# A change to a kernel

A Trainium2 kernel in Tile for eight cores. Each change is traced through the code before it is run; then its result is given, and at the end why.

## The inputs

From the reference program:

~~~python
D_MODEL = 1024
BATCH = 1
SEQ = 1024
DEPTH = 1
HEAD_DIM = 64
ATTN_HEADS_PER_GROUP = 8
DILATED_GROUPS = ((128, 1), (512, 4), (2048, 16))
N_GROUPS = 3
ATTN_WIDTH = ATTN_HEADS_PER_GROUP * HEAD_DIM
N_ATTN_HEADS = N_GROUPS * ATTN_HEADS_PER_GROUP
QBLOCK = 128
N_BUCKETS = 32
MAX_DISTANCE = 2048
RWKV_HEADS = 8
RWKV_HEAD_SIZE = 64
RWKV_WIDTH = RWKV_HEADS * RWKV_HEAD_SIZE
DECAY_LORA = 64
AAA_LORA = 64
GN_EPS = 64e-5
RMS_EPS = 1e-6
QKV_COLS = 3 * N_GROUPS * ATTN_WIDTH
OFF_ATTN_GATE = QKV_COLS
OFF_RWKV = OFF_ATTN_GATE + ATTN_WIDTH
RWKV_SHIFT_COLS = 3 * RWKV_WIDTH + DECAY_LORA + AAA_LORA
OFF_RWKV_GATE = OFF_RWKV + RWKV_SHIFT_COLS
OFF_MERGE = OFF_RWKV_GATE + RWKV_WIDTH
IN_COLS = OFF_MERGE + 2 * D_MODEL
kernel_name = "hybrid_dilated_attn_rwkv7_gated_merge"
_drawn_inputs = setup_float32
def setup_float32(seed: int = 0) -> dict:
    key = jax.random.key(0)
    ks = jax.random.split(key, 20)
    f32 = jnp.float32
    nrm = lambda k, shape: jax.random.normal(k, shape, f32)
    L = DEPTH
    return {
        "x": nrm(ks[0], (BATCH, SEQ, D_MODEL)),
        "pre_norm_gain": 1.0 + 0.05 * nrm(ks[1], (L, D_MODEL)),
        "w_in": nrm(ks[2], (L, D_MODEL, IN_COLS)) * D_MODEL ** -0.5,
        "rel_bias": 0.5 * nrm(ks[3], (N_BUCKETS, N_ATTN_HEADS)),
        "rwkv_shift_mix": jax.random.uniform(ks[4], (L, RWKV_SHIFT_COLS), f32),
        "rwkv_w0": jax.random.uniform(ks[5], (L, RWKV_WIDTH), f32, -6.0, 1.0),
        "rwkv_w_up": nrm(ks[6], (L, DECAY_LORA, RWKV_WIDTH)) * 0.5 * DECAY_LORA ** -0.5,
        "rwkv_a0": 0.5 * nrm(ks[7], (L, RWKV_WIDTH)),
        "rwkv_a_up": nrm(ks[8], (L, AAA_LORA, RWKV_WIDTH)) * 0.5 * AAA_LORA ** -0.5,
        "rwkv_k_k": 0.85 + 0.05 * nrm(ks[9], (L, RWKV_WIDTH)),
        "rwkv_k_a": 1.0 + 0.05 * nrm(ks[10], (L, RWKV_WIDTH)),
        "rwkv_r_k": 0.1 * nrm(ks[11], (L, RWKV_HEADS, RWKV_HEAD_SIZE)),
        "rwkv_ln_w": 1.0 + 0.05 * nrm(ks[12], (L, RWKV_WIDTH)),
        "rwkv_ln_b": 0.01 * nrm(ks[13], (L, RWKV_WIDTH)),
        "w_up_attn": nrm(ks[14], (L, ATTN_WIDTH, D_MODEL)) * ATTN_WIDTH ** -0.5,
        "w_up_rwkv": nrm(ks[15], (L, RWKV_WIDTH, D_MODEL)) * RWKV_WIDTH ** -0.5,
        "w_out": nrm(ks[16], (L, D_MODEL, D_MODEL)) * D_MODEL ** -0.5,
        "post_norm_gain": 1.0 + 0.05 * nrm(ks[17], (L, D_MODEL)),
    }
def setup_float32(seed=0):
    import zlib
    import numpy as np
    out = dict(_drawn_inputs(seed))
    spreads = {}
    factors = {'rwkv_w_up': 3.391, 'rwkv_ln_b': 8.0}
    for name, (base, spread) in spreads.items():
        noise = np.random.default_rng([zlib.crc32(name.encode()), seed]).standard_normal(out[name].shape)
        drawn = base * np.exp(spread * noise) if base else spread * noise
        out[name] = __import__('jax').numpy.asarray(drawn.astype(out[name].dtype))
    for name, factor in factors.items():
        out[name] = (out[name] * factor).astype(out[name].dtype)
    return out
def setup_inputs():
    return {k: jnp.asarray(v).astype(jnp.bfloat16) for k, v in setup_float32(0).items()}
~~~

## The kernel

This version passes the check below. Parts that the changes do not touch are left out, as marked.

~~~python
import math
from collections import deque
from contextlib import ExitStack
import ml_dtypes
import numpy as np
import concourse.bass as bass
from concourse import mybir
from concourse.kernels.custom_comms import mesh
from concourse.libnrt import PhysicalAddress, logical_to_physical_core_id
from concourse.replica_groups import get_dma_mask_from_physical
AF = mybir.ActivationFunctionType
ALU = mybir.AluOpType
AX = mybir.AxisListType
BF = mybir.dt.bfloat16
F32 = mybir.dt.float32
RG = [list(range(8))]
CORES = ("core_a", "core_b", "hbm")
T = 1024
QKV = 4608
OFF_GATE = 4608
OFF_RWKV = 5120
OFF_RGATE = 6784
OFF_MERGE = 7296
DIL = (1, 4, 16)
NEG = -1e30
# ... lines 26 to 40 left out
def _bucket(dist):
    d = np.maximum(np.asarray(dist), 0)
    ratio = np.log(np.maximum(d, 1).astype(np.float32) / 16) / np.float32(math.log(2048 / 16))
    large = np.minimum(16 + (ratio * 16).astype(np.int32), 31)
    return np.where(d < 16, d, large).astype(np.int32)
def _constants():
    eye = np.eye(128, dtype=np.float32)
# ... lines 48 to 50 left out
    mask_t = np.tile(np.concatenate([strict, incl], axis=1), (2, 1))
    mask_p = np.tile(strict.T, (2, 1))
    eye2 = np.tile(np.eye(64, dtype=np.float32), (2, 1))
    cen = np.tile(np.eye(64, dtype=np.float32) - 1.0 / 64, (2, 1))
# ... lines 55 to 81 left out
def kernel(tc, ins, outs):
    nc = tc.nc
    cst_np, hot_np = _constants()
    NCST = cst_np.shape[1]
# ... lines 86 to 88 left out
    vec_d = nc.dram_tensor("relvec", [1, 3 * 384], BF)
# ... lines 90 to 93 left out
    PS = bass.MemoryType.PSUM
    with tc.tile_pool(name="sb", bufs=1) as sb, tc.tile_pool(name="pr", bufs=4, space=PS) as pr_, tc.tile_pool(
        name="pp", bufs=2, space=PS
    ) as pp_, tc.tile_pool(name="pa", bufs=2, space=PS) as pa_:
        def st(shape, dt, name, tag=None):
            return sb.tile(shape, dt, name=name, tag=tag or name)
        def psum(pool, tag):
            def make(name, dt=F32):
                return pool.tile([128, 512 if dt == F32 else 1024], dt, name=name, tag=tag)
            return make
        prt, ppt, pat = psum(pr_, "pr"), psum(pp_, "pp"), psum(pa_, "pa")
        mm = nc.tensor.matmul
        pid = nc.sync.partition_id()
        def cols(off):
            return bass.ds(pid * 64 + off, 64)
        def c8(t):
            return t[:].rearrange("p (c t) -> p c t", c=8)
        I32 = mybir.dt.int32
        order = ExitStack()
        def rsqrt(dst, src, name):
            n = src.shape[1]
            half, sh, y, t = (st([128, n], d, name + s_) for d, s_ in ((F32, "h"), (I32, "i"), (F32, "y"), (F32, "t")))
            nc.vector.tensor_scalar(sh[:], src.bitcast(I32), 1, None, ALU.logical_shift_right)
            nc.vector.tensor_scalar(half[:], src, -0.5, None, ALU.mult)
            nc.vector.tensor_scalar(y[:].bitcast(I32), sh[:], -1, 0x5F3759DF, ALU.mult, ALU.add)
            for it in range(3):
                nc.vector.tensor_tensor(t[:], y[:], y[:], ALU.mult)
                nc.vector.tensor_tensor(t[:], t[:], half[:], ALU.mult)
                nc.vector.scalar_tensor_tensor(dst if it == 2 else y[:], t[:], 1.5, y[:], ALU.add, ALU.mult)
# ... lines 123 to 125 left out
        mhalf = st([128, 16], F32, "mhalf")
# ... lines 127 to 136 left out
        def take(n):
            o_[0] += n
            return cst[:, o_[0] - n : o_[0]]
        eye, flip, mask_t, mask_p, eye2, cen = (take(n) for n in (128, 128, 128, 64, 64, 64))
        sel1, exp1, sel2, exp2, mkm, selb = (take(n) for n in (64, 32, 8, 16, 384, 384))
        prm = st([10, 64], BF, "prm")
        NR = 10
# ... lines 144 to 173 left out
        lam = st([128, 8, 65], F32, "lam")
# ... lines 175 to 232 left out
        def hT(kt, half):
            return hq[kt // 2][:, 4 * half : 4 * half + 4, 128 * (kt % 2) : 128 * (kt % 2) + 128]
# ... lines 235 to 278 left out
        rkb = st([128, 64], BF, "rkb")
        nc.vector.tensor_copy(out=rkb[:], in_=pf[:, 4:5].to_broadcast([128, 64]))
        def P(j):
            return pf[:, j : j + 1]
        lo, hi = H = [slice(0, 64), slice(64, 128)]
        def each(fn, q=None):
            for c in range(8) if q is None else range(4 * q, 4 * q + 4):
                for hf in range(2):
                    fn(c, H[hf])
        def bc(ap, n, m=8):
            return ap.unsqueeze(1).to_broadcast([128, m, n])
        def c4(t):
            return t[:].rearrange("p (c t) -> p c t", c=4)
        def blk_(t, b):
            return t[:, 128 * b : 128 * b + 128]
        q01 = st([128, T], BF, "q01")
# ... lines 295 to 313 left out
        jobs = deque()
        def fill(n):
            for _ in range(min(n, len(jobs))):
                jobs.popleft()[1]()
        def upto(key):
            while any(k == key for k, _ in jobs):
                fill(1)
        def add(key, pool, name, steps, done):
            box = {}
            def run(n):
                if n == 0:
                    box["ps"] = pool(name)
                steps(n, box["ps"])
                if n == 7:
                    done(box["ps"])
            for n in range(8):
                jobs.append((key, lambda n=n: run(n)))
        def add_pair(j, a, b, pools=(ppt, ppt)):
            def make(half):
                def steps(kt, ps):
                    mm(ps[:], w_p[:, j, kt, :], hT(kt, half), start=kt == 0, stop=kt == 7)
                def done(ps):
                    evac(a[0], ps[lo, :], a[1], half, a[2])
                    evac(b[0], ps[hi, :], b[1], half, b[2])
                return steps, done
            for half in range(2):
                add(f"p{j}", pools[half], f"p_p{j}", *make(half))
        def add_fold(key, w, done):
            def steps(kt, ps):
                for half in range(2):
                    mm(ps[64 * half : 64 * half + 64, :], w(kt), hT(kt, half), start=kt == 0, stop=kt == 7)
            add(key, ppt, "p_" + key, steps, done)
        def add_gates(q):
            def steps(n, ps):
                d = n // 2
                for kt in range(4 * (n % 2), 4 * (n % 2) + 4):
                    mm(
                        blk_(ps, d),
                        w_m[q][:, kt, 128 * d : 128 * d + 128],
                        hown[:, kt, :],
                        start=kt == 0,
                        stop=kt == 7,
                    )
            def done(ps):
                nc.scalar.activation(tg[:, 4 * q : 4 * q + 4, :], c4(ps), AF.Tanh, scale=0.5)
            add(f"g{q}", ppt, "p_g", steps, done)
        zt = st([128, 512], BF, "zt", tag="sq")
        zs = st([128, 512], BF, "zs")
        zsh = st([128, 512], BF, "zsh", tag="fk")
        lz = st([128, 512], BF, "lz", tag="bb")
        def zr_done(ps):
            nc.scalar.activation(zt[:], ps[:], AF.Tanh, scale=0.5)
            nc.vector.scalar_tensor_tensor(zs[:], zt[:], 1.0, ps[:], ALU.add, ALU.mult)
            nc.gpsimd.tensor_scalar(zsh[:], zs[:], 0.5, None, ALU.mult)
            nc.gpsimd.tensor_scalar(lz[:], zs[:], P(20), None, ALU.mult)
        v0f = st([128, 512], BF, "v0f", tag="ta")
        def v0_done(ps):
            nc.scalar.activation(v0f[:], ps[:], AF.Copy)
        zas = st([64, T], BF, "zas")
        zat = st([128, 512], BF, "zat", tag="fk2")
        def za_done(ps):
            nc.scalar.activation(zat[:], ps[:], AF.Tanh, scale=0.5)
            for hf in range(2):
                nc.vector.scalar_tensor_tensor(
                    zas[:, 512 * hf : 512 * hf + 512], zat[H[hf], :], 1.0, ps[H[hf], :], ALU.add, ALU.mult
                )
        add_pair(0, (q01[lo], 0, 0.125), (q01[hi], 1, 0.125), (ppt, pat))
        add_pair(1, (k0z[lo], 0, None), (k1z[hi], 1, None))
        add_pair(2, (q2z[lo], 2, 0.125), (k2z[lo], 2, None))
        add_pair(3, (vp[lo], 1, None), (vp[hi], 2, None))
        add_fold("zr", lambda kt: w_f[:, kt, 3, :], zr_done)
        add_fold("v0", lambda kt: w_v0[:, kt, :], v0_done)
        add_gates(2)
        add_gates(3)
        add_fold("za", lambda kt: w_f[:, kt, 4, :], za_done)
        add_gates(0)
        add_gates(1)
        hk = st([128, 3, 2, 256], BF, "hk")
        pgb = st([128, 1024], BF, "pgb")
        def make_bias():
            rows = st([1, 3 * 384], BF, "rows1", tag="PT")
            for g in range(3):
                ps = pat("p_vec")
                mm(ps[0:1, 0:384], tab[:, 0:1], hot[:, 384 * g : 384 * g + 384], start=True, stop=True)
                nc.scalar.activation(rows[:, 384 * g : 384 * g + 384], ps[0:1, 0:384], AF.Copy)
            nc.sync.dma_start(out=vec_d[:, :], in_=rows[:])
            nc.vector.tensor_copy(out=hk[0:1, 0, 0, 0:1], in_=rk[0:1, 0:1])
            nc.vector.memset(hk[:, 0:2, 0, 0:128], NEG)
            hsrc = vec_d[0:1, 0:256].copy()
            src = bass.AP(tensor=hsrc.tensor, offset=hsrc.offset, ap=[[1, 128], [384, 3], [1, 256]])
            nc.sync.dma_start(out=hk[:, :, 1, :], in_=src)
            src = bass.AP(tensor=hsrc.tensor, offset=hsrc.offset + 128, ap=[[1, 128], [384, 2], [1, 128]])
            nc.sync.dma_start(out=hk[:, 0:2, 0, 128:256], in_=src)
            nc.sync.dma_start(out=hk[0:64, 2, 1, 0:64], in_=neg_d[:, :])
            for j in range(4):
                nc.sync.dma_start(
                    out=w_m[j][:],
                    in_=wv[:, :, OFF_MERGE + 512 * j : OFF_MERGE + 512 * j + 512],
                )
            for j, n in enumerate(("w_up_attn", "w_up_rwkv")):
                nc.sync.dma_start(out=w_u[:, j], in_=ins[n][0].rearrange("(k p) d -> p k d", p=128))
            nc.sync.dma_start(out=pgb[:], in_=ins["post_norm_gain"][0:1, :].to_broadcast([128, 1024]))
        order.enter_context(tc.manual_schedule(engines={mybir.EngineType.PE}))
        pk, pr, pv = ppt("p_k"), ppt("p_r"), pat("p_v")
        for k0 in (0, 2, 4, 6):
            for j, ps in ((1, pk), (0, pr), (2, pv)):
                for kt in range(k0, k0 + 2):
                    for half in range(2):
                        mm(ps[64 * half : 64 * half + 64, :], w_f[:, kt, j, :], hT(kt, half), start=kt == 0, stop=kt == 7)
        def mix_fold(ps, j, name):
            t = st([128, 512], BF, name)
            nc.scalar.activation(t[:], ps[:], AF.Copy, scale=P(11 + j))
            e = st([128, 1], F32, name + "e")
            nc.scalar.activation(e[64:128, :], ps[0:64, 511:512], AF.Copy, scale=pf[0:64, 5 + j : 6 + j])
            nc.vector.scalar_tensor_tensor(
                t[:, 1:512], ps[:, 0:511], P(5 + j), t[:, 1:512], ALU.mult, ALU.add
            )
            nc.vector.tensor_tensor(t[64:128, 0:1], t[64:128, 0:1], e[64:128, :], ALU.add)
            return t
# ... lines 433 to 436 left out
        nc.scalar.activation(low[0:64, :], low[0:64, :], AF.Tanh)
        psw, psa = prt("p_w"), prt("p_a")
        for r0, ps in ((0, psw), (64, psa)):
            for half in range(2):
                mm(
                    ps[64 * half : 64 * half + 64, :],
                    up2[r0 : r0 + 64, :],
                    low[r0 : r0 + 64, 512 * half : 512 * half + 512],
                    start=True,
                    stop=True,
                )
        fill(7)
        order.enter_context(tc.manual_schedule(engines={mybir.EngineType.PE, mybir.EngineType.DVE}))
        kx = mix_fold(pk, 1, "kx")
        thw = st([128, 512], F32, "thw")
        nc.scalar.activation(thw[:], psw[:], AF.Tanh, bias=P(15), scale=0.5)
        sq = st([128, 512], BF, "sq")
        nc.scalar.activation(sq[:], kx[:], AF.Square, scale=P(2))
        ta = st([128, 512], BF, "ta")
        nc.scalar.activation(ta[:], psa[:], AF.Tanh, bias=P(16), scale=0.5)
        pss = [prt("p_ss0"), prt("p_ss1")]
        for n in range(8):
            h0 = 64 * (n // 4)
            c0 = 128 * (n % 4)
            mm(pss[n // 4][:, n % 4 : n % 4 + 1], sq[h0 : h0 + 64, c0 : c0 + 128], ones[h0 : h0 + 64, 0:1], start=True, stop=True)
        fill(6)
        nc.vector.tensor_scalar(lam[:, :, 1:65], c8(thw), 1.0, None, ALU.add)
        Lp = st([128, 8, 65], F32, "Lp")
        nc.vector.tensor_tensor_scan(
            Lp[:].rearrange("p c t -> p (c t)"),
            smask[:].rearrange("p c t -> p (c t)"),
            lam[:].rearrange("p c t -> p (c t)"),
            0.0,
            ALU.mult,
            ALU.add,
        )
        e_in = st([128, 512], BF, "e_in")
        e_ex = st([128, 512], BF, "e_ex")
        e_ng = st([128, 512], BF, "e_ng")
        wc = st([128, 8], F32, "wc")
        nc.scalar.activation(c8(e_ng), Lp[:, :, 1:65], AF.Exp, scale=-C1)
        nc.scalar.activation(c8(e_ex), Lp[:, :, 0:64], AF.Exp, scale=C1)
        nc.scalar.activation(c8(e_in), Lp[:, :, 1:65], AF.Exp, scale=C1)
        nc.scalar.activation(wc[:], Lp[:, :, 64], AF.Exp, scale=C1)
        ssf = st([128, 8], F32, "ssf")
        for hf in range(2):
            nc.vector.tensor_scalar(ssf[:, 4 * hf : 4 * hf + 4], pss[hf][:, 0:4], 1e-24, None, ALU.max)
        rnf = st([128, 8], F32, "rnf")
        rsqrt(rnf[:], ssf[:], "rn")
        rnb = st([128, 8], BF, "rnb")
        nc.vector.tensor_copy(out=rnb[:], in_=rnf[:])
        psn = prt("p_rn")
        for n in range(8):
            h0 = 64 * (n // 4)
            c0 = 128 * (n % 4)
            mm(
                psn[h0 : h0 + 64, c0 : c0 + 128],
                rnb[:, n : n + 1].to_broadcast([128, 64]),
                eye,
                start=True,
                stop=True,
            )
        an = st([128, 512], BF, "an", tag="sq")
        ang = st([128, 512], BF, "ang", tag="bb")
        kn = st([128, 512], BF, "kn")
        bt = st([128, 8, 64], BF, "bt")
        ar = st([128, 8, 128], BF, "ar")
        nc.vector.tensor_scalar(an[:], ta[:], -0.5, -0.5, ALU.mult, ALU.add)
        nc.vector.tensor_tensor(ang[:], an[:], e_ng[:], ALU.mult)
        nc.vector.scalar_tensor_tensor(kn[:], kx[:], P(17), psn[:], ALU.mult, ALU.mult)
        nc.vector.tensor_tensor(bt[:], c8(kn), c8(ang), ALU.mult)
        ahead = nc.vector.tensor_tensor(ar[:, :, 0:64], c8(kn), c8(e_ex), ALU.mult)
        order.close()
        order.enter_context(tc.manual_schedule(engines={mybir.EngineType.PE}))
        nc.sync.dma_start(out=w_v0[:], in_=wv[:, :, cols(3072)])
        nc.sync.dma_start(out=w_f[:, :, 3, :], in_=wv[:, :, cols(OFF_RGATE)])
        nc.sync.dma_start(out=w_f[:, :, 4, :], in_=wv[:, :, cols(OFF_GATE)])
        with tc.issue_after(ahead.ins):
            rx = mix_fold(pr, 0, "rx")
            nc.vector.tensor_tensor(ar[:, :, 64:128], c8(rx), c8(e_in), ALU.mult)
            fk = st([128, 512], BF, "fk")
            nc.vector.tensor_scalar(fk[:], ta[:], P(18), P(19), ALU.mult, ALU.add)
            k2 = st([128, 512], BF, "k2")
            nc.vector.tensor_tensor(k2[:], kx[:], fk[:], ALU.mult)
            kt_ = st([128, 8, 64], BF, "kt_")
            nc.vector.tensor_tensor(kt_[:], c8(k2), c8(e_ng), ALU.mult)
            vx = mix_fold(pv, 2, "vx")
            rk = st([128, 512], BF, "rk")
            nc.vector.tensor_tensor(rk[:], rx[:], k2[:], ALU.mult)
        fill(5)
        Pn = st([128, 8, 64], BF, "Pn")
        ABb = st([128, 8, 128], BF, "ABb")
        ABk = st([128, 8, 128], BF, "ABk")
        Ws = [st([128, 8, 128], BF, f"W{n}", tag=f"W{n}") for n in range(2)]
        Ps = [Pn, st([128, 8, 64], BF, "Pc1")]
        TT = st([128, 8, 64], BF, "TT")
        bkT = st([128, 2, 8, 64], BF, "bkT")
        aR = st([128, 8, 128], BF, "aR")
        vT = st([128, 8, 64], BF, "vT")
        for q in range(2):
            s4 = slice(4 * q, 4 * q + 4)
            ps = c8(prt("p_P"))
            each(lambda c, h: mm(ps[h, c % 4, :], ar[h, c, 0:64], bt[h, c, :], start=True, stop=True), q)
            each(lambda c, h: mm(ps[h, 4 + c % 4, :], bt[h, c, :], ar[h, c, 0:64], start=True, stop=True), q)
            nc.vector.tensor_tensor(Pn[:, s4], ps[:, 0:4], bc(mask_p, 64, 4), ALU.mult)
            nc.vector.tensor_tensor(ABb[:, s4, 0:64], ps[:, 4:8], bc(mask_t[:, 0:64], 64, 4), ALU.mult)
        def side0():
            tok = prt("p_tok", BF)
            t = tok[:].rearrange("p (q c t) -> p q c t", q=2, c=8)
            each(lambda c, h: nc.tensor.transpose(t[h, 0, c, :], bt[h, c, :], eye[h, h]))
            each(lambda c, h: nc.tensor.transpose(t[h, 1, c, :], ar[h, c, 0:64], eye[h, h]))
            nc.scalar.activation(bkT[:, 0], t[:, 0], AF.Copy)
            nc.scalar.activation(aR[:, :, 0:64], t[:, 1], AF.Copy)
        def side1():
            ps = c8(prt("p_B"))
            each(lambda c, h: mm(ps[h, c, :], bt[h, c, :], ar[h, c, 64:128], start=True, stop=True))
            nc.vector.tensor_tensor(ABb[:, :, 64:128], ps, bc(mask_t[:, 64:128], 64), ALU.mult)
        def side2():
            for q in range(2):
                ps = c4(prt("p_K"))
                each(lambda c, h: mm(ps[h, c % 4, :], kt_[h, c, :], ar[h, c, :], start=True, stop=True), q)
                nc.vector.tensor_tensor(ABk[:, 4 * q : 4 * q + 4], ps, bc(mask_t, 128, 4), ALU.mult)
        def side3():
            tok = prt("p_tok", BF)
            t = tok[:].rearrange("p (q c t) -> p q c t", q=2, c=8)
            each(lambda c, h: nc.tensor.transpose(t[h, 0, c, :], kt_[h, c, :], eye[h, h]))
            nc.scalar.activation(bkT[:, 1], t[:, 0], AF.Copy)
            pv = prt("p_vc")
            each(lambda c, h: mm(c8(pv)[h, c, :], vx[h, 64 * c : 64 * c + 64], cen[h, :], start=True, stop=True))
            nc.scalar.activation(vT[:], c8(pv), AF.Copy)
        def side4():
            pR = prt("p_R")
            each(lambda c, h: mm(c8(pR)[h, c, :], ABk[h, c, 0:64], vT[h, c, :], start=True, stop=True))
            nc.scalar.activation(aR[:, :, 64:128], c8(pR), AF.Copy)
        sides = [side0, side1, side2, side3, side4, None]
        for lv in range(6):
            W, W2 = Ws[(lv + 1) % 2], Ws[lv % 2]
            Pc, Pc2 = Ps[lv % 2], Ps[(lv + 1) % 2]
            for q in range(2):
                s4 = slice(4 * q, 4 * q + 4)
                if lv == 0:
                    nc.vector.tensor_tensor(W2[:, s4, 64:128], ABb[:, s4, 0:64], bc(eye2, 64, 4), ALU.add)
                    pn = c8(prt("p_n"))
                    each(lambda c, h: mm(pn[h, c % 4, :], ABb[h, c, 0:64], Pc[h, c, :], start=True, stop=True), q)
                    each(lambda c, h: mm(pn[h, 4 + c % 4, :], Pc[h, c, :], ABb[h, c, 0:64], start=True, stop=True), q)
                    nc.vector.tensor_copy(out=Pc2[:, s4], in_=pn[:, 0:4])
                    nc.scalar.activation(W2[:, s4, 0:64], pn[:, 4:8], AF.Copy)
                elif lv < 5:
                    pw_, pq_ = c4(prt("p_W")), c8(prt("p_q"))
                    each(lambda c, h: mm(pw_[h, c % 4, :], Pc[h, c, :], W[h, c, :], start=True, stop=True), q)
                    each(lambda c, h: mm(pq_[h, c % 4, :], W[h, c, 0:64], Pc[h, c, :], start=True, stop=True), q)
                    if lv < 4:
                        nc.scalar.activation(W2[:, s4, 0:64], pw_[:, :, 0:64], AF.Copy)
                    nc.vector.tensor_tensor(W2[:, s4, 64:128], pw_[:, :, 64:128], W[:, s4, 64:128], ALU.add)
                    nc.scalar.activation(Pc2[:, s4], pq_[:, 0:4], AF.Copy)
                else:
                    pt_ = c8(prt("p_T"))
                    each(lambda c, h: mm(pt_[h, c % 4, :], Pc[h, c, :], W[h, c, 64:128], start=True, stop=True), q)
                    nc.vector.tensor_tensor(TT[:, s4], pt_[:, 0:4], W[:, s4, 64:128], ALU.add)
                if q == 0 and sides[lv]:
                    sides[lv]()
                if q == 1:
                    fill(3)
            if lv == 0:
                make_bias()
        GH = st([128, 8, 128], BF, "GH")
        for q in range(2):
            pG = c4(prt("p_G"))
            each(lambda c, h: mm(pG[h, c % 4, :], TT[h, c, :], aR[h, c, :], start=True, stop=True), q)
            if q == 0:
                nc.scalar.activation(GH[:, 0:4], pG, AF.Copy)
            else:
                nc.vector.tensor_copy(out=GH[:, 4:8], in_=pG)
        fill(3)
        MT = st([128, 8, 128], BF, "MT")
        dup = lambda ap: ap.unsqueeze(1).to_broadcast([64, 2, 64])
        for q in range(2):
            pM = c4(prt("p_M"))
            def trans(c, h):
                o = pM[h, c % 4, :].rearrange("p (d t) -> p d t", d=2)
                mm(o, GH[h, c, 0:64], dup(bkT[h, 0, c, :]), start=True, stop=False)
                mm(o, eye2[h, :], dup(eye2[h, :]), start=False, stop=True)
            each(trans, q)
            nc.scalar.activation(MT[:, 4 * q : 4 * q + 4, :], pM, AF.Copy)
        fill(1)
        pN, pQ = prt("p_N"), prt("p_Q")
        def trans2(c, h):
            mm(c8(pN)[h, c, :], bkT[h, 0, c, :], GH[h, c, 64:128], start=True, stop=False)
            mm(c8(pN)[h, c, :], bkT[h, 1, c, :], vT[h, c, :], start=False, stop=True)
        each(trans2)
        NW = st([128, 8, 64], F32, "NW", tag="Lp")
        nc.vector.tensor_tensor(NW[:], c8(pN), wc[:].unsqueeze(2).to_broadcast([128, 8, 64]), ALU.mult)
        each(lambda c, h: mm(c8(pQ)[h, c, :], GH[h, c, 0:64], ABb[h, c, 64:128], start=True, stop=True))
        upto("p2")
        qs = (q01, q01, q2z)
        ks = (k0z, k1z, k2z)
        mcb = st([128, 24], BF, "mcb")
        nmf = st([128, 24], F32, "nmf")
        pt = [st([128, 8, 256], BF, "pt0"), st([128, 8, 256], BF, "pt1"), st([128, 8, 128], BF, "pt2")]
        def scores(g, ck, pool):
            ps = pool("p_s")
            if g < 2:
                n, wd = 2, 256
                other = g == 0 and ck > 0
                bias = hk[:, 0, 1:2, :].to_broadcast([128, 2, 256]) if other else hk[:, g]
            else:
                n, wd = 4, 128
                bias = hk[:, 2, 1:2, 0:128].to_broadcast([128, 4, 128])
            p3 = ps[:].rearrange("p (e k) -> p e k", e=n)
            mm(p3, flip, bias, start=True, stop=False)
            first = []
            for e in range(n):
                blk = n * ck + e
                q = blk_(qs[g], blk)
                first.append(g == 2 or (blk == 0 if g == 0 else blk % 2 == 0))
                if not first[-1]:
                    mm(p3[:, e, 0:128], q, blk_(ks[g], blk - 1), start=False, stop=False)
                mm(p3[:, e, wd - 128 : wd], q, blk_(ks[g], blk), start=False, stop=e == n - 1)
            c0 = 8 * g + n * ck
            nc.vector.tensor_reduce(nmf[:, c0 : c0 + n], p3, AX.X, ALU.max, negate=True)
            for e in range(n):
                w0 = wd - 128 if first[e] else 0
                nc.scalar.activation(
                    pt[g][:, n * ck + e, w0:wd], p3[:, e, w0:wd], AF.Exp, bias=nmf[:, c0 + e : c0 + e + 1]
                )
        chunks = deque((g, ck) for g in range(3) for ck in range(4 if g < 2 else 2))
        pools = deque([pat, pat, prt, pat, pat, prt, pat, pat, prt, pat])
        Z = st([128, 16, 64], BF, "Z")
        nc.gpsimd.tensor_copy(out=Z[0:1, 0, 0:1], in_=rnf[0:1, 0:1])
        nc.gpsimd.memset(Z[:], 0.0)
        pZ = prt("p_Z")
        for n in range(15):
            c, h2 = n % 8, H[(n + 1) // 8]
            mm(c8(pZ)[:, c, :], MT[:, c, :], Z[:, n, :], start=True, stop=True)
            h = H[n // 8]
            nc.vector.scalar_tensor_tensor(
                Z[h2, n + 1, :], c8(pZ)[h, c, :], wc[h, c : c + 1], NW[h, c, :], ALU.mult, ALU.add
            )
            if chunks:
                scores(*chunks.popleft(), pools.popleft())
                fill(1)
            else:
                fill(2)
        one = st([128, 1], F32, "one")
        nc.vector.tensor_scalar(one[64:128, :], Z[64:128, 15, 0:1], 0.0, 1.0, ALU.mult, ALU.add)
        nc.vector.tensor_scalar(one[0:64, :], Z[0:64, 7, 0:1], 0.0, 1.0, ALU.mult, ALU.add)
        QT = st([128, 8, 64], BF, "QT", tag="Pn")
        nc.vector.scalar_tensor_tensor(QT[:], c8(pQ), one[:], ar[:, :, 64:128], ALU.mult, ALU.add)
        nc.vector.tensor_scalar(mcb[:], nmf[:], -1.0, None, ALU.mult)
        l1 = st([128, 8, 8], BF, "l1")
        nc.vector.tensor_tensor(
            l1[:], mcb[:, 8:16].unsqueeze(2).to_broadcast([128, 8, 8]), sel1.rearrange("p (b n) -> p b n", b=8), ALU.mult
        )
        l2 = st([128, 8, 8], BF, "l2")
        nc.vector.tensor_tensor(l2[:], mcb[:, 16:24].unsqueeze(2).to_broadcast([128, 8, 8]), bc(sel2, 8), ALU.mult)
        pm = pat("p_m")
        pm3 = pm[0:8, 0:384].rearrange("p (g t) -> p g t", g=3)
        mm(pm3[:, 0, :], mcb[:, 0:8], eye, start=True, stop=False)
        for r in range(4):
            for b in range(2):
                mm(
                    pm3[:, 1, :].rearrange("p (c r) -> p r c", r=4)[:, r, :],
                    l1[:, 2 * r + b, :],
                    exp1,
                    start=False,
                    stop=False,
                )
        for j in range(8):
# ... lines 705 to 716 left out
        for n in range(3):
            mm(pw3[:, n, :], selb[0:8, 128 * n : 128 * n + 128], m8[:], start=True, stop=True)
        mm(pw[:, 384:392], m8[:], eye[0:8, 0:8], start=True, stop=True)
        mkv = st([128, 3, 128], BF, "mkv")
        nc.vector.tensor_tensor(mkv[:], pw3, mkm.rearrange("p (n t) -> p n t", n=3), ALU.mult)
        ma = st([128, 24], F32, "ma")
        nc.vector.tensor_copy(out=ma[:, 0:8], in_=pw[:, 384:392])
        nc.vector.tensor_reduce(
            ma[:, 8:16].rearrange("p (r b) -> p r b", r=4),
            mkv[:, 0:2].rearrange("p b (c r) -> p r b c", r=4),
            AX.X,
            ALU.add,
        )
        nc.vector.tensor_reduce(ma[:, 16:24], mkv[:, 2].rearrange("p (c j e) -> p j c e", c=8, j=8), AX.XY, ALU.add)
        wd_ = st([128, 24], F32, "wd_")
        nc.vector.tensor_tensor(wd_[:], nmf[:], ma[:], ALU.add)
        wg = st([128, 24], F32, "wg")
        nc.scalar.activation(wg[:], wd_[:], AF.Exp, scale=-1.0)
        diag = st([128, 24, 128], BF, "diag")
        for n in range(24):
            if n % 5 in (1, 3):
                nc.scalar.activation(diag[:, n, :], eye, AF.Copy, scale=wg[:, n : n + 1])
            else:
                nc.vector.tensor_scalar(diag[:, n, :], eye, wg[:, n : n + 1], None, ALU.mult)
        upto("zr")
        pY = prt("p_Y")
        y3 = c8(pY)
        def yout(c, h):
            mm(y3[h, c, :], QT[h, c, :], Z[h, c + (8 if h.start else 0), :], start=True, stop=False)
            mm(y3[h, c, :], ABb[h, c, 64:128], GH[h, c, 64:128], start=False, stop=False)
            mm(y3[h, c, :], ABk[h, c, 64:128], vT[h, c, :], start=False, stop=True)
        each(yout)
        ysq = st([128, 8, 64], F32, "ysq", tag="lam")
        var, var2, rsd = (st([128, 8], F32, n) for n in ("var", "var2", "rsd"))
        yn = st([128, 8, 64], BF, "yn", tag="e_ng")
        og = st([128, 512], BF, "og", tag="e_ex")
        nc.scalar.activation(ysq[:], y3, AF.Square)
        nc.vector.tensor_reduce(var[:], ysq[:], AX.X, ALU.add)
        nc.vector.tensor_scalar(var2[:], var[:], 1.0 / 64, 64e-5, ALU.mult, ALU.add)
        rsqrt(rsd[:], var2[:], "rs")
        nc.vector.tensor_tensor(yn[:], y3, rsd[:].unsqueeze(2).to_broadcast([128, 8, 64]), ALU.mult)
        fill(4)
        pS = prt("p_S")
        for h in H:
            mm(pS[h, :], rkb[h, :], rk[h, :], start=True, stop=True)
        bz = st([128, 512], BF, "bz", tag="e_in")
        nc.vector.tensor_tensor(bz[:], vx[:], pS[:], ALU.mult)
        nc.vector.scalar_tensor_tensor(bz[:], bz[:], P(9), zsh[:], ALU.add, ALU.mult)
        us = []
        def exchange(j, sd):
            nm = "ra"[j]
            rc = st([128, 8, 128], BF, "recv_" + nm, tag="ABb" if j == 0 else "ABk")
            mesh.tile_mesh_alltoall_device(tc, rc[0:64], sd[:].rearrange("p (s f) -> p s f", s=8), replica_groups=RG)
            v4 = rc[:].rearrange("p (k e) t -> p k e t", e=2)
            nc.vector.tensor_copy(out=v4[64:128, :, 0, :], in_=v4[0:64, :, 1, :])
            u = st([128, 8, 128], BF, "u_" + nm, tag=f"W{j}")
            us.append((u, v4))
        def finish(j):
            u, v4 = us[j]
            nm = "ra"[j]
            for hf in range(2):
                ps = ppt("p_y" + nm)
                for d in range(4):
                    dt = 4 * hf + d
                    for k in range(4):
                        mm(blk_(ps, d), w_u[:, 1 - j, k, 128 * dt : 128 * dt + 128], v4[:, k, 0, :], start=k == 0, stop=k == 3)
                d4 = slice(4 * hf, 4 * hf + 4)
                t0 = 8 * (1 - j) + 4 * hf
                nc.vector.scalar_tensor_tensor(u[:, d4], tg[:, t0 : t0 + 4], 1.0, c4(ps), ALU.add, ALU.mult)
                if j == 1:
                    nc.vector.tensor_tensor(u[:, d4], u[:, d4], us[0][0][:, d4], ALU.add)
        items = []
        for g in range(3):
            for kb in range(8):
                two = (kb < 7) if g == 0 else (g == 1 and kb % 2 == 0)
                items += [(g, kb, kb + n) for n in range(2 if two else 1)]
        PT = st([128, 35, 128], BF, "PT")
        def weighted(i0):
            ps = (prt if (i0 // 4) % 2 else pat)("p_pt")
            part = items[i0 : i0 + 4]
            for n, (g, kb, qb) in enumerate(part):
                if g == 2:
                    lhs = pt[2][:, qb, :]
                else:
                    lhs = pt[g][:, qb, 128:256] if qb == kb else pt[g][:, qb, 0:128]
                mm(blk_(ps, n), lhs, diag[:, 8 * g + qb, :], start=True, stop=True)
            n = len(part)
            dst, src_ = PT[:, i0 : i0 + n, :], c4(ps)[:, 0:n]
            if (i0 // 4) % 2:
                nc.scalar.activation(dst, src_, AF.Copy)
            else:
                nc.vector.tensor_copy(out=dst, in_=src_)
        weighted(0)
        fill(2)
        weighted(4)
        fill(2)
        send = st([64, T], BF, "send")
        pO = prt("p_O", BF)
        each(lambda c, h: nc.tensor.transpose(pO[h, 64 * c : 64 * c + 64], yn[h, c, :], eye[h, h]))
        nc.vector.tensor_tensor(og[:], pO[:, 0:512], lz[:], ALU.mult)
        for hf in range(2):
            nc.vector.tensor_tensor(send[:, 512 * hf : 512 * hf + 512], og[H[hf], :], bz[H[hf], :], ALU.add)
        exchange(0, send)
        for i0 in range(8, 35, 4):
            weighted(i0)
            fill(1)
        upto("p3")
        upto("v0")
        t0, t12 = pat("p_vt", BF), pat("p_vt", BF)
        for b in range(4):
            nc.tensor.transpose(blk_(t0, b), blk_(v0f, b), eye)
        for b in range(8):
            nc.tensor.transpose(blk_(t12, b), blk_(vp, b), eye)
        t0 = t0[:, 0:512].rearrange("p (b f t) -> p f b t", b=4, f=2)
        t12 = t12[:].rearrange("p (b f t) -> p f b t", b=8, f=2)
        nc.scalar.activation(vaug[0][:, :, 0:64].rearrange("p (f b) t -> p f b t", f=2), t0, AF.Copy)
        nc.scalar.activation(vaug[1][:, :, 0:64], t12[:, 0], AF.Copy)
        nc.vector.tensor_copy(out=vaug[2][:, :, 0:64], in_=t12[:, 1])
        upto("za")
        upto("g3")
        w_o = []
        for n, t_ in enumerate(("w_m2", "w_m3")):
            w_o.append(st([128, 4, 1024], BF, f"w_o{n}", tag=t_))
            nc.sync.dma_start(
                out=w_o[n][:], in_=ins["w_out"][0].rearrange("(k p) d -> p k d", p=128)[:, 4 * n : 4 * n + 4, :]
            )
        pv = [prt("p_o0"), prt("p_o1")]
        todo = [[], []]
        for n, (g, kb, qb) in enumerate(items):
            lhs = vaug[g][:, kb, :]
            if g == 0:
                todo[qb // 4].append((blk_(pv[qb // 4], qb % 4), lhs, PT[:, n, :]))
            elif g == 1:
                o = pv[qb % 2][:].rearrange("p (i r) -> p r i", r=4)[:, qb // 2, :]
# ... lines 851 to 944 left out
~~~

## The check

Each version is built for the chip and then run in the instruction-level simulator with its race detector on. The run must end, and the outputs must be finite and agree with the reference within bounds. A version can fail by a data race, a semaphore race, a deadlock, NaN or inf, wrong values, a read of memory that it has not written, or a refusal by the build. The simulator fills memory that was never written with NaN and refuses most reads of bytes that still belong to an earlier tile. Tile gives a tile its slot at its first write; tiles of one tag take their slots in the order in which the code first writes them, while other ready work may be reordered; a deadlock over slots is found when the kernel is built.

## Change 1, to the kernel above

~~~diff
--- before.py
+++ after.py
@@ -357,20 +357,21 @@
             def done(ps):
                 nc.scalar.activation(tg[:, 4 * q : 4 * q + 4, :], c4(ps), AF.Tanh, scale=0.5)
             add(f"g{q}", ppt, "p_g", steps, done)
-        zt = st([128, 512], BF, "zt", tag="sq")
-        zs = st([128, 512], BF, "zs")
-        zsh = st([128, 512], BF, "zsh", tag="fk")
-        lz = st([128, 512], BF, "lz", tag="bb")
+        late = {}
         def zr_done(ps):
+            zt = st([128, 512], BF, "zt", tag="sq")
+            zs = st([128, 512], BF, "zs")
+            zsh = late["zsh"] = st([128, 512], BF, "zsh", tag="fk")
+            lz = late["lz"] = st([128, 512], BF, "lz", tag="bb")
             nc.scalar.activation(zt[:], ps[:], AF.Tanh, scale=0.5)
             nc.vector.scalar_tensor_tensor(zs[:], zt[:], 1.0, ps[:], ALU.add, ALU.mult)
             nc.gpsimd.tensor_scalar(zsh[:], zs[:], 0.5, None, ALU.mult)
             nc.gpsimd.tensor_scalar(lz[:], zs[:], P(20), None, ALU.mult)
-        v0f = st([128, 512], BF, "v0f", tag="ta")
         def v0_done(ps):
+            v0f = late["v0f"] = st([128, 512], BF, "v0f", tag="ta")
             nc.scalar.activation(v0f[:], ps[:], AF.Copy)
         zas = st([64, T], BF, "zas")
-        zat = st([128, 512], BF, "zat", tag="fk2")
+        zat = st([128, 512], BF, "zat")
         def za_done(ps):
             nc.scalar.activation(zat[:], ps[:], AF.Tanh, scale=0.5)
             for hf in range(2):
@@ -397,8 +398,7 @@
                 mm(ps[0:1, 0:384], tab[:, 0:1], hot[:, 384 * g : 384 * g + 384], start=True, stop=True)
                 nc.scalar.activation(rows[:, 384 * g : 384 * g + 384], ps[0:1, 0:384], AF.Copy)
             nc.sync.dma_start(out=vec_d[:, :], in_=rows[:])
-            nc.vector.tensor_copy(out=hk[0:1, 0, 0, 0:1], in_=rk[0:1, 0:1])
-            nc.vector.memset(hk[:, 0:2, 0, 0:128], NEG)
+            nc.gpsimd.memset(hk[:, 0:2, 0, 0:128], NEG)
             hsrc = vec_d[0:1, 0:256].copy()
             src = bass.AP(tensor=hsrc.tensor, offset=hsrc.offset, ap=[[1, 128], [384, 3], [1, 256]])
             nc.sync.dma_start(out=hk[:, :, 1, :], in_=src)
@@ -445,7 +445,7 @@
                     start=True,
                     stop=True,
                 )
-        fill(7)
+        fill(4)
         order.enter_context(tc.manual_schedule(engines={mybir.EngineType.PE, mybir.EngineType.DVE}))
         kx = mix_fold(pk, 1, "kx")
         thw = st([128, 512], F32, "thw")
@@ -459,7 +459,7 @@
             h0 = 64 * (n // 4)
             c0 = 128 * (n % 4)
             mm(pss[n // 4][:, n % 4 : n % 4 + 1], sq[h0 : h0 + 64, c0 : c0 + 128], ones[h0 : h0 + 64, 0:1], start=True, stop=True)
-        fill(6)
+        fill(9)
         nc.vector.tensor_scalar(lam[:, :, 1:65], c8(thw), 1.0, None, ALU.add)
         Lp = st([128, 8, 65], F32, "Lp")
         nc.vector.tensor_tensor_scan(
@@ -505,24 +505,10 @@
         nc.vector.tensor_tensor(ang[:], an[:], e_ng[:], ALU.mult)
         nc.vector.scalar_tensor_tensor(kn[:], kx[:], P(17), psn[:], ALU.mult, ALU.mult)
         nc.vector.tensor_tensor(bt[:], c8(kn), c8(ang), ALU.mult)
-        ahead = nc.vector.tensor_tensor(ar[:, :, 0:64], c8(kn), c8(e_ex), ALU.mult)
-        order.close()
-        order.enter_context(tc.manual_schedule(engines={mybir.EngineType.PE}))
+        nc.vector.tensor_tensor(ar[:, :, 0:64], c8(kn), c8(e_ex), ALU.mult)
         nc.sync.dma_start(out=w_v0[:], in_=wv[:, :, cols(3072)])
         nc.sync.dma_start(out=w_f[:, :, 3, :], in_=wv[:, :, cols(OFF_RGATE)])
         nc.sync.dma_start(out=w_f[:, :, 4, :], in_=wv[:, :, cols(OFF_GATE)])
-        with tc.issue_after(ahead.ins):
-            rx = mix_fold(pr, 0, "rx")
-            nc.vector.tensor_tensor(ar[:, :, 64:128], c8(rx), c8(e_in), ALU.mult)
-            fk = st([128, 512], BF, "fk")
-            nc.vector.tensor_scalar(fk[:], ta[:], P(18), P(19), ALU.mult, ALU.add)
-            k2 = st([128, 512], BF, "k2")
-            nc.vector.tensor_tensor(k2[:], kx[:], fk[:], ALU.mult)
-            kt_ = st([128, 8, 64], BF, "kt_")
-            nc.vector.tensor_tensor(kt_[:], c8(k2), c8(e_ng), ALU.mult)
-            vx = mix_fold(pv, 2, "vx")
-            rk = st([128, 512], BF, "rk")
-            nc.vector.tensor_tensor(rk[:], rx[:], k2[:], ALU.mult)
         fill(5)
         Pn = st([128, 8, 64], BF, "Pn")
         ABb = st([128, 8, 128], BF, "ABb")
@@ -547,24 +533,34 @@
             each(lambda c, h: nc.tensor.transpose(t[h, 1, c, :], ar[h, c, 0:64], eye[h, h]))
             nc.scalar.activation(bkT[:, 0], t[:, 0], AF.Copy)
             nc.scalar.activation(aR[:, :, 0:64], t[:, 1], AF.Copy)
+        fk, k2, rk = (st([128, 512], BF, n) for n in ("fk", "k2", "rk"))
+        kt_ = st([128, 8, 64], BF, "kt_")
+        mixed = {}
         def side1():
+            rx = mixed["r"] = mix_fold(pr, 0, "rx")
+            nc.vector.tensor_tensor(ar[:, :, 64:128], c8(rx), c8(e_in), ALU.mult)
             ps = c8(prt("p_B"))
             each(lambda c, h: mm(ps[h, c, :], bt[h, c, :], ar[h, c, 64:128], start=True, stop=True))
             nc.vector.tensor_tensor(ABb[:, :, 64:128], ps, bc(mask_t[:, 64:128], 64), ALU.mult)
         def side2():
+            nc.vector.tensor_scalar(fk[:], ta[:], P(18), P(19), ALU.mult, ALU.add)
+            nc.vector.tensor_tensor(k2[:], kx[:], fk[:], ALU.mult)
+            nc.vector.tensor_tensor(kt_[:], c8(k2), c8(e_ng), ALU.mult)
             for q in range(2):
                 ps = c4(prt("p_K"))
                 each(lambda c, h: mm(ps[h, c % 4, :], kt_[h, c, :], ar[h, c, :], start=True, stop=True), q)
                 nc.vector.tensor_tensor(ABk[:, 4 * q : 4 * q + 4], ps, bc(mask_t, 128, 4), ALU.mult)
         def side3():
+            vx = mixed["v"] = mix_fold(pv, 2, "vx")
             tok = prt("p_tok", BF)
             t = tok[:].rearrange("p (q c t) -> p q c t", q=2, c=8)
             each(lambda c, h: nc.tensor.transpose(t[h, 0, c, :], kt_[h, c, :], eye[h, h]))
             nc.scalar.activation(bkT[:, 1], t[:, 0], AF.Copy)
-            pv = prt("p_vc")
-            each(lambda c, h: mm(c8(pv)[h, c, :], vx[h, 64 * c : 64 * c + 64], cen[h, :], start=True, stop=True))
-            nc.scalar.activation(vT[:], c8(pv), AF.Copy)
+            pvc = prt("p_vc")
+            each(lambda c, h: mm(c8(pvc)[h, c, :], vx[h, 64 * c : 64 * c + 64], cen[h, :], start=True, stop=True))
+            nc.scalar.activation(vT[:], c8(pvc), AF.Copy)
         def side4():
+            nc.vector.tensor_tensor(rk[:], mixed["r"][:], k2[:], ALU.mult)
             pR = prt("p_R")
             each(lambda c, h: mm(c8(pR)[h, c, :], ABk[h, c, 0:64], vT[h, c, :], start=True, stop=True))
             nc.scalar.activation(aR[:, :, 64:128], c8(pR), AF.Copy)
@@ -596,7 +592,7 @@
                 if q == 0 and sides[lv]:
                     sides[lv]()
                 if q == 1:
-                    fill(3)
+                    fill(2)
             if lv == 0:
                 make_bias()
         GH = st([128, 8, 128], BF, "GH")
@@ -627,6 +623,8 @@
         NW = st([128, 8, 64], F32, "NW", tag="Lp")
         nc.vector.tensor_tensor(NW[:], c8(pN), wc[:].unsqueeze(2).to_broadcast([128, 8, 64]), ALU.mult)
         each(lambda c, h: mm(c8(pQ)[h, c, :], GH[h, c, 0:64], ABb[h, c, 64:128], start=True, stop=True))
+        QT = st([128, 8, 64], BF, "QT", tag="Pn")
+        nc.vector.tensor_tensor(QT[:], c8(pQ), ar[:, :, 64:128], ALU.add)
         upto("p2")
         qs = (q01, q01, q2z)
         ks = (k0z, k1z, k2z)
@@ -677,11 +675,18 @@
                 fill(1)
             else:
                 fill(2)
-        one = st([128, 1], F32, "one")
-        nc.vector.tensor_scalar(one[64:128, :], Z[64:128, 15, 0:1], 0.0, 1.0, ALU.mult, ALU.add)
-        nc.vector.tensor_scalar(one[0:64, :], Z[0:64, 7, 0:1], 0.0, 1.0, ALU.mult, ALU.add)
-        QT = st([128, 8, 64], BF, "QT", tag="Pn")
-        nc.vector.scalar_tensor_tensor(QT[:], c8(pQ), one[:], ar[:, :, 64:128], ALU.mult, ALU.add)
+        pY = prt("p_Y")
+        y3 = c8(pY)
+        def yout(c, h):
+            mm(y3[h, c, :], QT[h, c, :], Z[h, c + (8 if h.start else 0), :], start=True, stop=False)
+            mm(y3[h, c, :], ABb[h, c, 64:128], GH[h, c, 64:128], start=False, stop=False)
+            mm(y3[h, c, :], ABk[h, c, 64:128], vT[h, c, :], start=False, stop=True)
+        each(yout)
+        ysq = st([128, 8, 64], F32, "ysq", tag="lam")
+        var, var2, rsd = (st([128, 8], F32, n) for n in ("var", "var2", "rsd"))
+        yn = st([128, 8, 64], BF, "yn", tag="e_ng")
+        og = st([128, 512], BF, "og", tag="e_ex")
+        nc.scalar.activation(ysq[:], y3, AF.Square)
         nc.vector.tensor_scalar(mcb[:], nmf[:], -1.0, None, ALU.mult)
         l1 = st([128, 8, 8], BF, "l1")
         nc.vector.tensor_tensor(
@@ -738,30 +743,6 @@
                 nc.scalar.activation(diag[:, n, :], eye, AF.Copy, scale=wg[:, n : n + 1])
             else:
                 nc.vector.tensor_scalar(diag[:, n, :], eye, wg[:, n : n + 1], None, ALU.mult)
-        upto("zr")
-        pY = prt("p_Y")
-        y3 = c8(pY)
-        def yout(c, h):
-            mm(y3[h, c, :], QT[h, c, :], Z[h, c + (8 if h.start else 0), :], start=True, stop=False)
-            mm(y3[h, c, :], ABb[h, c, 64:128], GH[h, c, 64:128], start=False, stop=False)
-            mm(y3[h, c, :], ABk[h, c, 64:128], vT[h, c, :], start=False, stop=True)
-        each(yout)
-        ysq = st([128, 8, 64], F32, "ysq", tag="lam")
-        var, var2, rsd = (st([128, 8], F32, n) for n in ("var", "var2", "rsd"))
-        yn = st([128, 8, 64], BF, "yn", tag="e_ng")
-        og = st([128, 512], BF, "og", tag="e_ex")
-        nc.scalar.activation(ysq[:], y3, AF.Square)
-        nc.vector.tensor_reduce(var[:], ysq[:], AX.X, ALU.add)
-        nc.vector.tensor_scalar(var2[:], var[:], 1.0 / 64, 64e-5, ALU.mult, ALU.add)
-        rsqrt(rsd[:], var2[:], "rs")
-        nc.vector.tensor_tensor(yn[:], y3, rsd[:].unsqueeze(2).to_broadcast([128, 8, 64]), ALU.mult)
-        fill(4)
-        pS = prt("p_S")
-        for h in H:
-            mm(pS[h, :], rkb[h, :], rk[h, :], start=True, stop=True)
-        bz = st([128, 512], BF, "bz", tag="e_in")
-        nc.vector.tensor_tensor(bz[:], vx[:], pS[:], ALU.mult)
-        nc.vector.scalar_tensor_tensor(bz[:], bz[:], P(9), zsh[:], ALU.add, ALU.mult)
         us = []
         def exchange(j, sd):
             nm = "ra"[j]
@@ -806,25 +787,36 @@
                 nc.scalar.activation(dst, src_, AF.Copy)
             else:
                 nc.vector.tensor_copy(out=dst, in_=src_)
+        upto("zr")
+        pS = prt("p_S")
+        for h in H:
+            mm(pS[h, :], rkb[h, :], rk[h, :], start=True, stop=True)
+        bz = st([128, 512], BF, "bz", tag="e_in")
+        nc.vector.tensor_tensor(bz[:], mixed["v"][:], pS[:], ALU.mult)
+        nc.vector.scalar_tensor_tensor(bz[:], bz[:], P(9), late["zsh"][:], ALU.add, ALU.mult)
+        nc.vector.tensor_reduce(var[:], ysq[:], AX.X, ALU.add)
+        nc.vector.tensor_scalar(var2[:], var[:], 1.0 / 64, 64e-5, ALU.mult, ALU.add)
+        nc.gpsimd.tensor_tensor(rsd[:], var2[:], mhalf[:, 0:8], ALU.pow)
         weighted(0)
         fill(2)
         weighted(4)
         fill(2)
+        for i0 in range(8, 35, 4):
+            weighted(i0)
+            fill(1)
+        nc.vector.tensor_tensor(yn[:], y3, rsd[:].unsqueeze(2).to_broadcast([128, 8, 64]), ALU.mult)
         send = st([64, T], BF, "send")
         pO = prt("p_O", BF)
         each(lambda c, h: nc.tensor.transpose(pO[h, 64 * c : 64 * c + 64], yn[h, c, :], eye[h, h]))
-        nc.vector.tensor_tensor(og[:], pO[:, 0:512], lz[:], ALU.mult)
+        nc.vector.tensor_tensor(og[:], pO[:, 0:512], late["lz"][:], ALU.mult)
         for hf in range(2):
             nc.vector.tensor_tensor(send[:, 512 * hf : 512 * hf + 512], og[H[hf], :], bz[H[hf], :], ALU.add)
         exchange(0, send)
-        for i0 in range(8, 35, 4):
-            weighted(i0)
-            fill(1)
         upto("p3")
         upto("v0")
         t0, t12 = pat("p_vt", BF), pat("p_vt", BF)
         for b in range(4):
-            nc.tensor.transpose(blk_(t0, b), blk_(v0f, b), eye)
+            nc.tensor.transpose(blk_(t0, b), blk_(late["v0f"], b), eye)
         for b in range(8):
             nc.tensor.transpose(blk_(t12, b), blk_(vp, b), eye)
         t0 = t0[:, 0:512].rearrange("p (b f t) -> p f b t", b=4, f=2)
~~~

### Trace

**1. The hunks, in order.**
- - Tile calls for `zt`, `zs`, `zsh`, `lz`, `v0f` move into the `done` functions; `zsh`, `lz` and `v0f` are reached through `late`. `zat` changes tag from "fk2" to "zat".
- In `make_bias`, the one-element copy from `rk` goes, and the memset of `hk` moves to GpSimd.
- - Fills change: 7 to 4, 6 to 9, and 3 to 2 per level; the `fill(4)` before `pS` goes.
- `order.close()` and the PE-only re-entry go, so DVE stays in manual order.
- The `rx`, `fk`, `k2`, `kt_`, `vx`, `rk` work moves into `side1` to `side4`. `pr` (pool pp) and `pv` (pool pa) therefore live longer.
- `QT` moves ahead of the scan and loses `one`.
- `pY`, `yout` and `ysq` come right after the scan.
- `pS`, `bz`, `var`, `rsd` come just before `weighted(0)`. `rsd` becomes a GpSimd `pow` with `mhalf`.
- `yn` and `exchange(0, send)` follow all the `weighted` calls.

**2. New names, first write before first read.** `late["zsh"]` is read in `bz` and `late["lz"]` in `og`, both after `upto("zr")`. That call pops jobs until no "zr" remains, and n == 7 runs `zr_done`. `late["v0f"]` is read after `upto("v0")`. `mixed["r"]` is set in `side1` (lv 1) and read in `side4` (lv 4). `mixed["v"]` is set in `side3` and read at `bz`. Python scoping: `side3` now uses the outer `pv`. Its former local `pv = prt("p_vc")` would have shadowed it, but is renamed `pvc`. The outer `pv = [prt("p_o0"), ...]` runs long after `side3` is called. Every name resolves to the intended tile.

**3. Shared SBUF tags with one slot.** "sq": `sq`, `an`, `zt`; `an` is last read by `ang`, long before job 71. "fk": `fk` is written in `side2` and read by `k2`, and `zsh` comes at job 71. Is job 71 after lv 2? Counting: 4 + 9 + 5 = 18 before the levels, then 20, 22, 24, 26, 28, 30. At `side2` 22 jobs have run, so `fk` precedes `zsh`. "ta": `ta` is last read by `fk` in `side2`; `v0f` is at job 79. "bb": `ang` is read by `bt`; `lz` is later. "Pn": `QT` needs the last read of `Pn`, in lv 4 (lv 5 uses `Ps[1]`), which is before it. "e_in" is last read in `side1`, and `bz` is after; "e_ng" in `side2`, and `yn` is after; "e_ex" by `ar`, and `og` is after; "lam" by the scan, and `ysq` is after. No tag needs a release that lies behind its own successor.

**4. Pool pp: does holding `pr` until lv 1 block PE?** It has two slots, taken by `pk` and `pr`. Job 0 (`p0`, half 0, ppt) needs one. `kx = mix_fold(pk, ...)` releases `pk`; it reads only `pk` and constants, so it does not wait on the blocked PE stream. `psw` and `psa` were issued before job 0. `p0` half 0 ends with job 7, inside `fill(9)`, where `evac` frees it. Job 16 (`p1` half 0) is in `fill(5)`, and `pr` is still held. If slots had to rotate strictly, job 16 would wait for `rx`, which DVE reaches only after `Pn` products that PE issues after job 16: a cycle. But slots come from a free pool, so job 16 takes the slot that `p0` half 0 gave back. Jobs 16 to 23 finish in lv 2, and `pr` is released in lv 1. Two live tiles at most, so the question closes.

**5. Pool pa.** `pv` holds one of two slots until `side3`. `p0` half 1 (jobs 8 to 15) uses the other and ends inside `fill(5)`. `make_bias`, after lv 0, needs `p_vec` three times; each is copied out by ACT before the next is needed, so one slot suffices. `scores` starts after `pv` is gone.

**6. Pool pr, four slots.** In lv 1, q = 0, `pw_` and `pq_` have their readers written before `side1`, which adds `p_B`: three at most. `pN` and `pQ` are read by `NW` and the new `QT`. During the scan `pZ` stays with one `p_s`. After it `pY` stays until `yn`; beside it come `p_S`, read by `bz`, and one `p_pt` at a time. Lines 705 to 716 are left out, including the definition of `pw`; even one more slot there fits. `yn` reads `y3` before `pO` is read. `p_o0` and `p_o1` come afterwards.

**7. DVE in program order to the end of `order`.** Could DVE wait on something that PE issues after work depending on DVE? In each place the producer comes earlier in the code: `rx` before `p_B`; `kt_` before `p_K`; `vx` before `p_vc`; `rk` before `p_S`. `exchange` makes DVE wait for the all-to-all, but `send` is already written by then, and each core does the same. Program order of PE and DVE is one common order, so no cycle of data dependencies arises; the slots are the matter of steps 3 to 6. Lines deciding where `order` closes are left out.

**8. Values.** The old `one` was `Z * 0.0 + 1.0`, so `QT` equals `pQ + ar` as before. `ar[:, :, 64:128]` is written in `side1` before `side2`, `p_B` and `QT` read it. `QT` has one PSUM input and one SBUF input, legal on VectorE. `yout` has the same three products in sequence per block, so an opening flag cannot cut an unfinished sum of the same quadrant. `Z[:, 15]` and `Z[0:64, 7]` are written before it, and Tile orders those reads.

**9. `hk` memset and `pow`.** The memset touches SBUF columns 0:128 of row 0, apart from the DMA columns 128:256; the removed copy only delayed it, and its element was overwritten. GpSimd is allowed on SBUF. `var2`, `mhalf[:, 0:8]` and `rsd` are all SBUF float32 [128, 8], since GpSimd cannot touch PSUM (the Trainium skill, "PSUM — Partial Sum Buffer"). The write of `mhalf` lies in left-out lines 127 to 136; its name and shape [128, 16] fit -0.5, which makes `rsd` the inverse root. The Trainium skill does not say whether `pow` is accepted there.

**10. Jobs at the tail.** After `upto("p2")` 48 jobs; the scan adds 10 + 10 = 68; `upto("zr")` gives 72; then 2 + 2 + 7 = 83. `upto("za")` brings both versions to 104, so the remainder meets the same queue.

**11. Space.** `zat` may add 1 KiB if "fk2" was shared; `one` and the four "rs" scratch tiles go. Growth is small.

**12. Weighing.** No step ends in a failure. The riskiest new access is job 16's write to pool pp while `pr` is still held; the `done` of `p0` half 0, run in `fill(9)`, frees its slot. The remaining doubt is the unseen `mhalf` write and the tail under DVE order. The forecast is that the version passes.

Verdict before the run: it passes the check (chance of passing: 82 in 100).

### Result

The version passed the check.

## Why change 1 passed

A near version read memory that it had not written, or went out of bounds:

~~~text
concourse.bass_interp.WorkerFailure: Worker process crashed during simulation: 1 (exit code 1), 2 (exit code 1), 3 (exit code 1), 4 (exit code 1), 5 (exit code 1), 6 (exit code 1), 7 (exit code 1), 8 (exit code 1)
Worker 1 raised RuntimeError: Attempt to read data for sbuf tensor rk_529 (id: 100) accessed memory that's uninitialized
(The other workers' errors are in this exception's `raised`, and on stderr.)
~~~

From that version to this one (the hunks that bear on the fault; 4 others are left out):

~~~diff
--- before.py
+++ after.py
@@ -398,6 +399,5 @@
                 nc.scalar.activation(rows[:, 384 * g : 384 * g + 384], ps[0:1, 0:384], AF.Copy)
             nc.sync.dma_start(out=vec_d[:, :], in_=rows[:])
-            nc.vector.tensor_copy(out=hk[0:1, 0, 0, 0:1], in_=rk[0:1, 0:1])
-            nc.vector.memset(hk[:, 0:2, 0, 0:128], NEG)
+            nc.gpsimd.memset(hk[:, 0:2, 0, 0:128], NEG)
             hsrc = vec_d[0:1, 0:256].copy()
             src = bass.AP(tensor=hsrc.tensor, offset=hsrc.offset, ap=[[1, 128], [384, 3], [1, 256]])
~~~

The easiest place to break was `make_bias`, which runs after level 0 (`if lv == 0: make_bias()`). In the earlier kernel it held `nc.vector.tensor_copy(out=hk[0:1, 0, 0, 0:1], in_=rk[0:1, 0:1])`. That was safe because `rk` was written in the `with tc.issue_after(ahead.ins):` block, before the levels began.

The change moves the write of `rk` into `side4`, called in level 4: `nc.vector.tensor_tensor(rk[:], mixed["r"][:], k2[:], ALU.mult)`. The tile is declared before the levels, so the name resolves, but its bytes are unwritten at level 0. The checked version drops the copy, and the memset that overwrote its one element no longer depends on `rk`. The first remaining printed read is `mm(pS[h, :], rkb[h, :], rk[h, :], ...)`, after `side4`.

The near version kept the copy, and its message names exactly that tile: "sbuf tensor rk_529 ... accessed memory that's uninitialized". The deciding rule, from the check and the message, is that a VectorE copy's read of never-written SBUF memory is refused. Tile cannot order a read behind a write that comes later in the code. The four other differing hunks are not printed; the message implicates none of them.

The trace in hindsight. The forecast was right. Step 9 touched the decisive line: "the removed copy only delayed it, and its element was overwritten". That describes the earlier kernel, but the step did not ask what `in_=rk[0:1, 0:1]` would read once `rk` is written in `side4`; step 2's list of names omits `rk` too.

Recounted: 18 jobs before the levels, 22 at `side2`, 48, 68, 72, 83, then 104; job 16 falls in `fill(5)`.

Steps 6 (`pw`), 7 (where `order` closes) and 9 (the write of `mhalf`) rested on left-out lines, and for `pow` step 9 found nothing in the skill. The pass settles these doubts, and the slot questions of steps 4 and 5, for the build and simulator only; a chip is not run.

To carry over. When a tile's first write is moved later into a helper, list every remaining read of that tile, including small ordering copies in other helpers, and place each by call time against the new write. A tile declared early is not a tile written early.
